# A change to a kernel

A Trainium2 kernel in Tile for eight cores. Each change is traced through the code before it is run; then its result is given, and at the end why.

## The inputs

From the reference program:

~~~python
D_MODEL = 1024
BATCH = 1
SEQ = 256
DEPTH = 2
GRID_W = 64
N_MEM = 256
HEAD_DIM = 64
NORM_EPS = 1e-6
MEM_HEADS = 4
MEM_DIM = MEM_HEADS * HEAD_DIM
MIX_DIM = D_MODEL - MEM_DIM
NA_HEADS = MIX_DIM // HEAD_DIM
NA_WIN_H = 8
NA_WIN_W = 16
NA_QBLK_W = 16
NA_KBLK_W = NA_QBLK_W + NA_WIN_W
NA_IN = 3 * MIX_DIM + MEM_DIM
GLA_HEADS = 4
GLA_DK = MIX_DIM // 2 // GLA_HEADS
GLA_DV = MIX_DIM // GLA_HEADS
GLA_GATE_RANK = 16
GLA_TAU = 16.0
GLA_CHUNK = 64
GLA_IN = 2 * GLA_HEADS * GLA_DK + 2 * MIX_DIM + 2 * GLA_GATE_RANK + MEM_DIM
N_GROUPS = 4
EXPERTS_PER_GROUP = 8
N_EXPERTS = N_GROUPS * EXPERTS_PER_GROUP
TOP_K = 2
EXPERT_FF = 512
MOE_BLOCK = 256
N_NA_LAYERS = (DEPTH + 1) // 2
N_GLA_LAYERS = DEPTH // 2
kernel_name = "hybrid_na_gla_hmoe_encoder"
_drawn_inputs = setup_float32
def setup_float32(seed: int = 0) -> dict:
    key = jax.random.key(0)
    ks = jax.random.split(key, 21)
    nrm = lambda k, shape, s: jax.random.normal(k, shape, jnp.float32) * s
    D = D_MODEL
    return {
        "x": nrm(ks[0], (BATCH, SEQ, D), 1.0),
        "mem": nrm(ks[1], (BATCH, N_MEM, D), 1.0),
        "mem_norm": 1.0 + nrm(ks[2], (D,), 0.02),
        "final_norm": 1.0 + nrm(ks[3], (D,), 0.02),
        "norm_mix": 1.0 + nrm(ks[4], (DEPTH, D), 0.02),
        "norm_ffn": 1.0 + nrm(ks[5], (DEPTH, D), 0.02),
        "w_mem_kv": nrm(ks[6], (DEPTH, D, 2 * MEM_DIM), D ** -0.5),
        "w_out": nrm(ks[7], (DEPTH, D, D), D ** -0.5),
        "na_w_in": nrm(ks[8], (N_NA_LAYERS, D, NA_IN), D ** -0.5),
        "na_rpb": nrm(ks[9], (N_NA_LAYERS, NA_HEADS, 2 * NA_WIN_H - 1, 2 * NA_WIN_W - 1), 0.1),
        "gla_w_in": nrm(ks[10], (N_GLA_LAYERS, D, GLA_IN), D ** -0.5),
        "gla_gate_up": nrm(ks[11], (N_GLA_LAYERS, 2, GLA_GATE_RANK, GLA_HEADS * GLA_DK), GLA_GATE_RANK ** -0.5),
        "gla_gate_bias": nrm(ks[12], (N_GLA_LAYERS, 2, GLA_HEADS * GLA_DK), 0.1),
        "gla_out_norm": 1.0 + nrm(ks[13], (N_GLA_LAYERS, GLA_DV), 0.02),
        "moe_w_group": nrm(ks[14], (DEPTH, D, N_GROUPS), D ** -0.5),
        "moe_b_group": nrm(ks[15], (DEPTH, N_GROUPS), 0.01),
        "moe_w_router": nrm(ks[16], (DEPTH, D, N_EXPERTS), D ** -0.5),
        "moe_b_router": nrm(ks[17], (DEPTH, N_EXPERTS), 0.01),
        "moe_w1": nrm(ks[18], (DEPTH, N_EXPERTS, D, EXPERT_FF), D ** -0.5),
        "moe_w3": nrm(ks[19], (DEPTH, N_EXPERTS, D, EXPERT_FF), D ** -0.5),
        "moe_w2": nrm(ks[20], (DEPTH, N_EXPERTS, EXPERT_FF, D), EXPERT_FF ** -0.5),
    }
def setup_float32(seed=0):
    import zlib
    import numpy as np
    out = dict(_drawn_inputs(seed))
    spreads = {}
    factors = {'mem_norm': 8.0,
     'final_norm': 27.043,
     'moe_b_group': 29.672,
     'na_rpb': 4.206,
     'gla_gate_up': 4.6,
     'gla_gate_bias': 8.0,
     'gla_out_norm': 31.44,
     'moe_b_router': 8.0,
     'norm_ffn': 2.672}
    for name, (base, spread) in spreads.items():
        noise = np.random.default_rng([zlib.crc32(name.encode()), seed]).standard_normal(out[name].shape)
        drawn = base * np.exp(spread * noise) if base else spread * noise
        out[name] = __import__('jax').numpy.asarray(drawn.astype(out[name].dtype))
    for name, factor in factors.items():
        out[name] = (out[name] * factor).astype(out[name].dtype)
    return out
def setup_inputs():
    return {k: jnp.asarray(v).astype(jnp.bfloat16) for k, v in setup_float32(0).items()}
~~~

## The kernel

This version passes the check below. Parts that the changes do not touch are left out, as marked.

~~~python
import numpy as np
from concourse import mybir
import concourse.bass as bass
A8 = ("core_a", "core_b", "hbm")
BF, F32, F16 = mybir.dt.bfloat16, mybir.dt.float32, mybir.dt.float16
AF = mybir.ActivationFunctionType
OP = mybir.AluOpType
X = mybir.AxisListType.X
G8 = [list(range(8))]
EPS = 1e-6
NEG = -30000.0
def input_shard_spec():
    return {
        "moe_w1": (None, A8, None, None),
        "moe_w3": (None, A8, None, None),
        "moe_w2": (None, A8, None, None),
        "w_out": (None, None, A8),
        "moe_w_group": (None, A8, None),
        "moe_w_router": (None, A8, None),
    }
def _consts():
    i = np.arange(128)
# ... lines 23 to 27 left out
    maskrev = np.concatenate([m[::-1], m[::-1]], 0)
    U = (i[:, None] < i[None, :]).astype(np.float32)
    iota = np.tile(np.arange(32, dtype=np.float32)[None, :] - 64.0, (128, 1))
    blk = (i[:, None] // 32 == np.arange(4)[None, :]).astype(np.float32)
    after = (c[None, :] >= i[:, None] % 64).astype(np.float32)
    before = (c[None, :] <= i[:, None] % 64).astype(np.float32)
    a = np.concatenate([ident, maskrev, ident[::-1]], 1)
    b = np.concatenate([U, iota, blk, after, before], 1)
    import ml_dtypes
    return a.astype(ml_dtypes.bfloat16), b.astype(ml_dtypes.bfloat16)
def kernel(tc, ins, outs):
    with tc.manual_schedule():
        _program(tc, ins, outs)
def _program(tc, ins, outs):
    nc = tc.nc
    V, S, P, T, SY = nc.vector, nc.scalar, nc.gpsimd, nc.tensor, nc.sync
    ET = mybir.EngineType
    ENGINES = [ET.PE, ET.Activation, ET.DVE, ET.SP, ET.Pool]
    SYNC = mybir.DependencyInfo(mybir.DependencyClass.Sync, mybir.DependencyReason.DATA)
    ca, cb = _consts()
    dca = nc.inline_tensor(ca, name="cst_a")
    dcb = nc.inline_tensor(cb, name="cst_b")
    with (
        tc.tile_pool(name="sb", bufs=1) as sb,
        tc.tile_pool(name="wt", bufs=4) as wt,
        tc.tile_pool(name="ps", bufs=8, space=bass.MemoryType.PSUM) as pp,
    ):
        def t(shape, dt, name, tag=None):
            return sb.tile(shape, dt, name=name, tag=tag or name)
        def ps(shape, dt, name):
            return pp.tile(shape, dt, name=name, tag="ps")
        wz = t([128, 512], BF, "wz")
        V.memset(wz[:], 0.0)
        def warm(n):
            w = ps([128, 512], F32, "w")
            for _ in range(n):
                T.matmul(w[:], wz[:, 0:128], wz[:], start=True, stop=True)
        xm = t([128, 2, 2, 1024], BF, "xm")
        x, mem = xm[:, 0], xm[:, 1]
        CA = t([128, 448], BF, "CA")
        CB = t([128, 292], BF, "CB")
        grow = t([40, 128], BF, "grow")
        xv = ins["x"][0].rearrange("(i p) d -> p i d", p=128)
        mv_ = ins["mem"][0].rearrange("(i p) d -> p i d", p=128)
        SY.dma_start(out=x[:, 0], in_=xv[:, 0])
        S.dma_start(out=CA[:, 0:320], in_=dca[:, :])
        S.preload_act_table_set("natural_log_exp_and_others")
        SY.dma_start(out=x[:, 1], in_=xv[:, 1])
        SY.dma_start(out=mem, in_=mv_)
        P.dma_start(out=grow[0:16, :], in_=ins["norm_mix"][:].rearrange("l (k p) -> (l k) p", p=128))
        P.dma_start(out=grow[16:32, :], in_=ins["norm_ffn"][:].rearrange("l (k p) -> (l k) p", p=128))
        P.dma_start(out=grow[32:40, :], in_=ins["mem_norm"][:].rearrange("(k p) -> k p", p=128))
        pid = SY.partition_id()
        pidv = V.partition_id()
        pidp = P.partition_id()
        pidt = T.partition_id()
        wq = t([128, 8, 128], BF, "wq")
        wkk = t([128, 8, 128], BF, "wkk")
        wv = t([128, 8, 128], BF, "wv")
        naw = ins["na_w_in"][0].rearrange("(k p) f -> p k f", p=128)
        mkw = ins["w_mem_kv"][:].rearrange("l (k p) f -> l p k f", p=128)
        hi6t = (pidt + 2) // 8
        mo = (pid % 2) * 128
        no = (pid % 6) * 128
        with tc.If(pid < 6) as cmp:
            SY.dma_start(out=wq[:], in_=naw[:, :, bass.ds(no, 128)])
            SY.dma_start(out=wkk[:], in_=naw[:, :, bass.ds(no + 768, 128)])
            SY.dma_start(out=wv[:], in_=naw[:, :, bass.ds(no + 1536, 128)])
        with cmp.Else():
            SY.dma_start(out=wq[:], in_=naw[:, :, bass.ds(mo + 2304, 128)])
            SY.dma_start(out=wkk[:], in_=mkw[0][:, :, bass.ds(mo, 128)])
            SY.dma_start(out=wv[:], in_=mkw[0][:, :, bass.ds(mo + 256, 128)])
        rb = t([128, 2, 256], BF, "rb")
        h0 = (pid % 6) * 2
        rp = ins["na_rpb"][:].flatten()
        for u in range(2):
            win_ = rp[bass.ds(h0 * 465 + (4 + u) * 31 - 48, 800)]
            win_ = bass.AP(win_.tensor, win_.offset, [[1, 64], [465, 2], [1, 256]])
            SY.dma_start(out=rb[64 * u:64 * u + 64], in_=win_)
        SY.dma_start(out=CB[:], in_=dcb[:, :])
        wo0 = t([128, 8, 128], BF, "wo0")
        SY.dma_start(out=wo0[:], in_=ins["w_out"][0].rearrange("(k p) f -> p k f", p=128))
        wrt = t([128, 2, 36], BF, "wrt")
        P.dma_start(out=wrt[:, :, 0:4], in_=ins["moe_w_group"][:].rearrange("l p f -> p l f"))
        P.dma_start(out=wrt[:, :, 4:36], in_=ins["moe_w_router"][:].rearrange("l p f -> p l f"))
        hdp = pidp // 2
        rbias = t([128, 2, 12], BF, "rbias")
        P.dma_start(out=rbias[:, :, 0:4], in_=ins["moe_b_group"][:].unsqueeze(0).to_broadcast([128, 2, 4]))
        P.dma_start(out=rbias[:, :, 4:12], in_=ins["moe_b_router"][:, bass.ds(hdp * 8, 8)].unsqueeze(0).to_broadcast([128, 2, 8]))
        ident = CA[:, 0:128]
        mask = CA[:, 128:192]
        Um = CB[:, 0:128]
        iota = CB[:, 128:160]
        blk = CB[:, 160:164]
        after, before = CB[:, 164:228], CB[:, 228:292]
        onesb = t([128, 128], BF, "onesb")
        MU = t([128, 2, 256], BF, "MU")
        W1, W3, W2 = {}, {}, {}
        flight = []
        DEPTH = 4
        def wload(dst, src, after=None):
            d = SY.dma_start(out=dst, in_=src)
            if after is not None:
                tc.add_manual_dep(d.ins, after.ins.name, SYNC, reason="load behind the exchange")
            if len(flight) >= DEPTH:
                tc.add_manual_dep(d.ins, flight[-DEPTH].name, SYNC, reason="bounded weight loads in flight")
            flight.append(d.ins)
        def load_experts(l, after=None):
            for nm, D in (("w1", W1), ("w3", W3)):
                for e in range(4):
                    D[l, e] = wt.tile([128, 8, 512], BF, name=nm)
                for h in range(4):
                    for e in range(4):
                        wsrc = ins["moe_" + nm][l, e].rearrange("(k p) f -> p k f", p=128)
                        wload(D[l, e][:, 2 * h:2 * h + 2], wsrc[:, 2 * h:2 * h + 2], after)
                        after = None
            for e in range(4):
                W2[l, e] = wt.tile([128, 4, 1024], BF, name="w2")
            for f0, f1, c0, c1 in ((0, 2, 0, 512), (2, 4, 0, 512), (0, 4, 512, 768), (0, 4, 768, 1024)):
                for e in range(4):
                    wsrc = ins["moe_w2"][l, e].rearrange("(k p) f -> p k f", p=128)
                    wload(W2[l, e][:, f0:f1, c0:c1], wsrc[:, f0:f1, c0:c1])
        load_experts(0)
        wl = t([128, 8, 640], BF, "wl")
        glw = ins["gla_w_in"][0].rearrange("(k p) f -> p k f", p=128)
        hd = pid // 2
        wmk = t([128, 8, 96], BF, "wmk", "wq")
        wload(wl[:, :, 0:96], glw[:, :, bass.ds(hd * 96, 96)])
        wload(wmk[:, :, 0:64], mkw[1][:, :, bass.ds(hd * 64, 64)])
        wload(wl[:, :, 96:192], glw[:, :, bass.ds(hd * 96 + 384, 96)])
        wload(wmk[:, :, 64:96], mkw[1][:, :, bass.ds(pid * 32 + 256, 32)])
        wload(wl[:, :, 544:608], glw[:, :, bass.ds(hd * 64 + 2336, 64)])
        wload(wl[:, :, 608:640], glw[:, :, 2304:2336])
        wo1 = t([128, 8, 128], BF, "wo1", "wo0")
        w1o = ins["w_out"][1]
        def load_mixer_kv(after):
            wload(wl[:, :, 192:448], glw[:, :, bass.ds(hd * 192 + 768, 256)], after)
            wload(wl[:, :, 448:544], glw[:, :, bass.ds(pid * 96 + 1536, 96)])
            wload(wo1[0:96, :, :], w1o[0:768, :].rearrange("(k p) f -> p k f", p=96))
            wload(wo1[96:128, :, :], w1o[768:1024, :].rearrange("(k p) f -> p k f", p=32))
        gub = t([64, 2, 96], BF, "gub")
        gu = t([64, 2, 96], F16, "gu")
        P.memset(gub[:], 0.0)
        pmx = [t([128, 10], BF, f"pmx{l}") for l in range(2)]
        for l in range(2):
            P.memset(pmx[l][:, 9:10], 0.0)
        for u in range(2):
            P.dma_start(out=gub[32 * u:32 * u + 16, 0, :], in_=ins["gla_gate_up"][0, 0, :, bass.ds(hdp * 96, 96)])
            P.dma_start(out=gub[32 * u + 16:32 * u + 32, 1, :], in_=ins["gla_gate_up"][0, 1, :, bass.ds(hdp * 96, 96)])
        gbb = t([1, 2, 96], BF, "gbb")
        P.dma_start(out=gbb[:], in_=ins["gla_gate_bias"][:, :, bass.ds(hdp * 96, 96)])
        onb = t([128, 96], BF, "onb")
        P.dma_start(out=onb[:], in_=ins["gla_out_norm"][:, bass.ds((pidp % 2) * 96, 96)].to_broadcast([128, 96]))
        P.memset(onesb[:], 1.0)
        P.memset(MU[:], 1.0)
        for ch in range(4):
            pu = slice(64 * (ch % 2), 64 * (ch % 2) + 64)
            P.tensor_copy(MU[pu, ch // 2, 64 * ch:64 * ch + 64], after[pu])
        fnb = t([128, 128], BF, "fnb")
        P.dma_start(out=fnb[:], in_=ins["final_norm"][bass.ds(pidp * 128, 128)].unsqueeze(0).to_broadcast([128, 128]))
        epst = t([128, 1], F32, "epst")
        V.memset(epst[:], EPS)
        onesf = t([128, 128], F32, "onesf")
        V.memset(onesf[:], 1.0)
        onesr = t([1, 256], BF, "onesr")
        V.memset(onesr[:], 1.0)
        V.memset(CA[:, 320:448], 0.0)
        identf = t([128, 128], F32, "identf")
        V.tensor_copy(identf[:], ident)
        warm(7)
        gT_ps = ps([128, 40], BF, "gT_ps")
        T.transpose(gT_ps[:], grow[:], ident[0:40, 0:40])
        gT = t([128, 40], F32, "gT")
        V.tensor_copy(gT[:], gT_ps[:])
        gmix0, gffn, gmem = gT[:, 0:8], (gT[:, 16:24], gT[:, 24:32]), gT[:, 32:40]
        hi6v = (pidv + 2) // 8
        junk = t([128, 1024], F32, "junk")
        junk2 = t([128, 256], F32, "junk2")
        ssq = t([128, 4], F32, "ssq")
        rs4 = t([128, 4], F32, "rs4")
        for i in range(2):
            S.activation(junk[:], x[:, i], AF.Square, accum_out=ssq[:, i:i + 1])
        XH = t([128, 2, 8, 256], F16, "XH")
        XL = t([128, 2, 8, 256], F16, "XL")
        def rsqrt(dst, src, n):
            S.activation(dst, src, AF.Ln, bias=epst[:], scale=1.0 / n)
            S.activation(dst, dst, AF.Exp, scale=-0.5)
        def hilo(k2, a, g, hi, lo):
            xp = ps([128, 2, 256], F32, "xp")
            for kk in range(2):
                k = 2 * k2 + kk
                for i in range(2):
                    T.matmul(xp[:, kk, 128 * i:128 * i + 128], a[:, i, 128 * k:128 * k + 128], ident, start=True, stop=True)
            for kk in range(2):
                k = 2 * k2 + kk
                S.activation(hi[:, k], xp[:, kk], AF.Copy, scale=g[:, k:k + 1])
            for kk in range(2):
                k = 2 * k2 + kk
                V.scalar_tensor_tensor(lo[:, k], xp[:, kk], g[:, k:k + 1], hi[:, k], OP.mult, OP.subtract)
        Js = t([128, 128], BF, "Js")
        V.tensor_copy(Js[:], CA[:, bass.ds(hi6v * 128 + 192, 128)])
        for k2 in range(4):
            hilo(k2, x, gmix0, XH[:, 0], XL[:, 0])
        for k2 in range(4):
            hilo(k2, mem, gmem, XH[:, 1], XL[:, 1])
        for i in range(2):
            S.activation(junk[:], mem[:, i], AF.Square, accum_out=ssq[:, 2 + i:3 + i])
        rsqrt(rs4[:], ssq[:], 1024)
        bias = t([128, 2, 2, 256], BF, "bias", "bias")
        for h in range(2):
            for qt in range(2):
                r0 = rb[:, h, 62 * (1 - qt):62 * (1 - qt) + 157]
                win = bass.AP(r0.tensor, r0.offset, [list(r0.ap[0]), [31, 4], [1, 64]])
                V.tensor_tensor(bias[:, h, qt].rearrange("p (a b) -> p a b", a=4), win,
                                mask.unsqueeze(1).to_broadcast([128, 4, 64]), OP.add)
        rsx, rsm = rs4[:, 0:2], rs4[:, 2:4]
        rss = t([128, 2], F32, "rss")
        V.tensor_copy(rss[:], rs4[:, bass.ds(hi6v * 2, 2)])
        def own(a, k, c0, c1):
            return a[:, bass.ds(hi6t, 1), k, c0:c1].rearrange("p a f -> p (a f)")
        q_ps = ps([128, 256], F32, "q_ps")
        for k in range(8):
            T.matmul(q_ps[:], wq[:, k], XH[:, 0, k], start=(k == 0), stop=False)
            T.matmul(q_ps[:], wq[:, k], XL[:, 0, k], start=False, stop=(k == 7))
        k_ps = ps([128, 256], F32, "k_ps")
        for k in range(8):
            T.matmul(k_ps[:], wkk[:, k], own(XH, k, 0, 256), start=(k == 0), stop=False)
            T.matmul(k_ps[:], wkk[:, k], own(XL, k, 0, 256), start=False, stop=(k == 7))
        v_ps = [ps([128, 128], F32, "v_ps") for i in range(2)]
        def v_proj(i):
            for k in range(8):
                T.matmul(v_ps[i][:], own(XH, k, 128 * i, 128 * i + 128), wv[:, k], start=(k == 0), stop=False)
                T.matmul(v_ps[i][:], own(XL, k, 128 * i, 128 * i + 128), wv[:, k], start=False, stop=(k == 7))
        v_proj(0)
        def bcrow(cols, name):
            p = ps([128, 256], F32, name + "_ps")
            for i in range(2):
                T.matmul(p[:, 128 * i:128 * i + 128], cols[:, i:i + 1].to_broadcast([128, 128]), identf[:], start=True, stop=True)
            return p
        bcs_ps = bcrow(rss[:], "bcs")
        bcx_ps = bcrow(rsx, "bcx")
        qT = t([128, 256], F32, "qT")
        kT = t([128, 256], F32, "kT")
        bcx = t([128, 256], F32, "bcx")
        bcs = t([128, 256], F32, "bcs")
        bcm = t([128, 256], F32, "bcm")
        v0 = t([128, 2, 128], F16, "v0")
        S.copy(bcs[:], bcs_ps[:])
        S.activation(bcx[:], bcx_ps[:], AF.Copy, scale=0.125)
        V.tensor_tensor(kT[:], k_ps[:], bcs[:], OP.mult)
        V.tensor_tensor(qT[:], q_ps[:], bcx[:], OP.mult)
        ident16 = t([128, 128], F16, "ident16")
        V.tensor_copy(ident16[:], ident)
        s_ps = [ps([128, 2, 256], F32, "s_ps") for h in range(2)]
        for h in range(2):
            hh = slice(64 * h, 64 * h + 64)
            for qt in range(2):
                T.matmul(s_ps[h][:, qt], qT[hh, 128 * qt:128 * qt + 128], kT[hh, :], start=True, stop=False)
                T.matmul(s_ps[h][:, qt], Js[:], bias[:, h, qt], start=False, stop=True)
        v_proj(1)
        nm = [t([128, 2], F32, f"nm{h}") for h in range(2)]
        sm = [t([128, 2], F32, f"sm{h}") for h in range(2)]
        pr_ = [t([128, 2, 256], F32, f"pr{h}") for h in range(2)]
        p16 = [t([128, 2, 256], F16, f"p16{h}") for h in range(2)]
        pt = [t([128, 2, 256], F16, f"pt{h}") for h in range(2)]
        for h in range(2):
            V.tensor_reduce(nm[h][:], s_ps[h][:], X, OP.max, negate=True)
        for h in range(2):
            for qt in range(2):
                S.activation(pr_[h][:, qt], s_ps[h][:, qt], AF.Exp, bias=nm[h][:, qt:qt + 1], accum_out=sm[h][:, qt:qt + 1])
            S.activation(v0[:, h], v_ps[h][:], AF.Copy, scale=rss[:, h:h + 1])
        def norm_transpose(h):
            V.reciprocal(sm[h][:], sm[h][:])
            for qt in range(2):
                V.tensor_scalar(p16[h][:, qt], pr_[h][:, qt], sm[h][:, qt:qt + 1], None, OP.mult)
            tp = [ps([128, 256], F16, "tp") for kt in range(2)]
            for kt in range(2):
                for qt in range(2):
                    T.transpose(tp[kt][:, 128 * qt:128 * qt + 128], p16[h][:, qt, 128 * kt:128 * kt + 128], ident16[:])
            S.copy(pt[h][:, 0], tp[0][:])
            V.tensor_copy(pt[h][:, 1], tp[1][:])
        o_ps = ps([128, 256], F32, "o_ps")
        def pv(h):
            hh = slice(64 * h, 64 * h + 64)
            for kt in range(2):
                T.matmul(o_ps[hh, :], v0[:, kt, hh], pt[h][:, kt], start=(kt == 0), stop=(kt == 1))
        norm_transpose(0)
        pv(0)
        norm_transpose(1)
        pv(1)
        att0 = t([128, 256], F16, "att0")
        S.copy(att0[:], o_ps[:])
        def allgather(dst, src, pat="R p f -> S p R f"):
            with tc.collective(replica_groups=G8, shared_outs=[dst[:]], sems=1) as cc:
                inc = cc.remote_dma_broadcast_einops(dst[:], src[:], remote_sem=cc.sems[0], repeat=pat)
                cc.wait_inc(cc.sems[0], inc, acquire=[dst[:]])
        def alltoall(dst, src, pat="R p S f -> S p R f"):
            with tc.collective(replica_groups=G8, shared_outs=[dst[:]], sems=1) as cc:
                inc = cc.remote_dma_broadcast_einops(dst[:], src[:], remote_sem=cc.sems[0], rearrange=pat)
                cc.wait_inc(cc.sems[0], inc, acquire=[dst[:]])
        att_all = t([128, 8, 256], F16, "att_all0", "XL")
        allgather(att_all, att0)
        xs = t([128, 2, 128], BF, "xs")
        V.tensor_copy(xs[:], x[:, :, bass.ds(pidv * 128, 128)])
        gslf = t([128, 4], F32, "gslf")
        V.tensor_copy(gslf[:, 0:1], gT[:, bass.ds(pidv + 16, 1)])
        V.tensor_copy(gslf[:, 1:2], gT[:, bass.ds(pidv + 24, 1)])
        V.tensor_copy(gslf[:, 2:3], gT[:, bass.ds(pidv + 8, 1)])
        gwr = t([128, 2, 36], F32, "gwr")
        for l in range(2):
            V.tensor_scalar(gwr[:, l], wrt[:, l], gslf[:, l:l + 1], None, OP.mult)
        def mixer_tail(l, att_all, wo, res, resT, yrecv, maps):
            pT = ps([128, 256], F32, "pT")
            pN = ps([128, 2, 128], F32, "pN")
            if l == 0:
                for i in range(2):
                    T.matmul(pT[:, 128 * i:128 * i + 128], xs[:, i], ident, start=(i == 0), stop=False, skip_group_check=True)
                T.matmul(pN[:].rearrange("p a b -> p (a b)"), ident, xs[:].rearrange("p a b -> p (a b)"), start=True, stop=False, skip_group_check=True)
            else:
                T.matmul(pT[:], identf[:], resT[:], start=True, stop=False, skip_group_check=True)
                T.matmul(pN[:].rearrange("p a b -> p (a b)"), identf[:], res[:].rearrange("p a b -> p (a b)"), start=True, stop=False, skip_group_check=True)
                for i in range(2):
                    for r in range(8):
                        T.matmul(pN[:, i], maps[:, r, 128 * i:128 * i + 128], yrecv[:, r], start=False, stop=False, skip_group_check=True)
            if l == 0:
                warm(6)
            for c in range(8):
                T.matmul(pT[:], wo[:, c], att_all[:, c], start=False, stop=(c == 7), skip_group_check=True)
            x1T = t([128, 256], F32, f"x1T{l}", "x1T0")
            sq = t([128, 256], F32, f"sq{l}", "Tsq")
            S.copy(x1T[:], pT[:])
            S.activation(sq[:], pT[:], AF.Square)
            for i in range(2):
                for c in range(8):
                    T.matmul(pN[:, i], att_all[:, c, 128 * i:128 * i + 128], wo[:, c], start=False, stop=(c == 7), skip_group_check=True)
                if i == 0:
                    lp = ps([128, 2, 37], F32, "lp")
                    for j in range(2):
                        T.matmul(lp[:, j, 1:37], x1T[:, 128 * j:128 * j + 128], gwr[:, l], start=True, stop=True)
                    for j in range(2):
                        T.matmul(lp[:, j, 0:1], sq[:, 128 * j:128 * j + 128], onesf[:, 0:1], start=True, stop=True)
                    pay = t([128, 8, 2, 13], F32, f"pay{l}", "Tpay")
                    V.tensor_copy(pay[:, :, :, 0:5].rearrange("p r j c -> p j r c"), lp[:, :, 0:5].unsqueeze(2).to_broadcast([128, 2, 8, 5]))
                    for j in range(2):
                        V.tensor_copy(pay[:, :, j, 5:13].rearrange("p (g u) e -> p g u e", u=2),
                                      lp[:, j, 5:37].rearrange("p (g e) -> p g e", g=4).unsqueeze(2).to_broadcast([128, 4, 2, 8]))
            x1 = t([128, 2, 128], F32, f"x1_{l}")
            x1h = t([128, 2, 128], F16, f"x1h{l}", "Tx1h")
            S.copy(x1h[:], pN[:])
            V.tensor_copy(x1[:], pN[:])
            pall = t([128, 8, 26], F32, f"pall{l}", "Tpall")
            xall = t([128, 8, 256], F16, f"xall{l}", "sh")
            with tc.collective(replica_groups=G8, shared_outs=[pall[:], xall[:]], sems=2) as cc:
                i0 = cc.remote_dma_broadcast_einops(pall[:], pay[:].rearrange("p r j c -> p r (j c)"), remote_sem=cc.sems[0], rearrange="R p S f -> S p R f")
                i1 = cc.remote_dma_broadcast_einops(xall[:], x1h[:].rearrange("p a b -> p (a b)"), remote_sem=cc.sems[1], repeat="R p f -> S p R f")
                cc.wait_inc(cc.sems[0], i0, acquire=[pall[:]])
                cc.wait_inc(cc.sems[1], i1, acquire=[xall[:]])
            return x1, x1h, x1T, pall, xall
        def route(l, pall):
            lg = t([128, 2, 13], F32, f"lg{l}", "Tlg")
            pv4 = pall[:].rearrange("p r (i c) -> p i c r", i=2)
            rst = t([128, 2], F32, f"rst{l}", "Trst")
            V.tensor_reduce(lg[:, :, 0], pv4[:, :, 0], X, OP.add)
            rsqrt(rst[:], lg[:, :, 0], 1024)
            V.tensor_reduce(lg[:, :, 1:13], pv4[:, :, 1:13], X, OP.add)
            L = t([128, 2, 12], F32, f"L{l}", "TL")
            for i in range(2):
                V.scalar_tensor_tensor(L[:, i], lg[:, i, 1:13], rst[:, i:i + 1], rbias[:, l], OP.mult, OP.add)
            gl, el = L[:, :, 0:4], L[:, :, 4:12]
            gmx = t([128, 2], F32, f"gmx{l}", "Tgmx")
            V.tensor_reduce(gmx[:], gl, X, OP.max)
            m8 = t([128, 2, 8], F32, f"m8{l}", "Tm8")
            for i in range(2):
                V.max(m8[:, i], el[:, i])
            sel = t([128, 2], F32, f"sel{l}", "Tsel")
            V.tensor_tensor(sel[:].unsqueeze(2), L[:, :, bass.ds(pidv // 2, 1)], gmx[:].unsqueeze(2), OP.is_ge)
            msk = t([128, 2, 8], F32, f"msk{l}", "Tmsk")
            ex = t([128, 2, 12], F32, f"ex{l}", "Tex")
            mk = t([128, 2, 4], BF, f"mk{l}", "Tmk")
            for i in range(2):
                V.scalar_tensor_tensor(mk[:, i], L[:, i, bass.ds((pidv % 2) * 4 + 4, 4)], m8[:, i, 1:2], sel[:, i:i + 1].to_broadcast([128, 4]), OP.is_ge, OP.mult)
            pos = ps([128, 3, 4], F32, "pos")
            T.matmul(pos[:, 0], Um, mk[:, 0], start=True, stop=True)
            T.matmul(pos[:, 1], Um, mk[:, 1], start=True, stop=False)
            T.matmul(pos[:, 1], onesb, mk[:, 0], start=False, stop=True)
            T.matmul(pos[:, 2], onesb, mk[:, 0], start=True, stop=False)
            T.matmul(pos[:, 2], onesb, mk[:, 1], start=False, stop=True)
            V.tensor_tensor(ex[:, :, 0:8], el, m8[:, :, 0:1].to_broadcast([128, 2, 8]), OP.subtract)
            V.tensor_tensor(ex[:, :, 8:12], gl, gmx[:].unsqueeze(2).to_broadcast([128, 2, 4]), OP.subtract)
            S.activation(ex[:], ex[:], AF.Exp)
            S.preload_act_table(AF.Silu)
            pm = pmx[l][:, 0:8].rearrange("p (i e) -> p i e", i=2)
            V.scalar_tensor_tensor(pm, mk[:], -64.0, pos[:, 0:2], OP.mult, OP.add)
            V.tensor_reduce(pmx[l][:, 8:9], pos[:, 2], X, OP.max)
            mall = t([128, 8, 10], BF, f"mall{l}", "Tmall")
            allgather(mall, pmx[l])
            Sx = t([128, 2, 128], F16, f"Sx{l}", "TSx")
            for i in range(2):
                V.tensor_tensor(Sx[:, i].rearrange("p (e s) -> p e s", e=4), pm[:, i].unsqueeze(2).to_broadcast([128, 4, 32]),
                                iota.unsqueeze(1).to_broadcast([128, 4, 32]), OP.is_equal)
            V.tensor_tensor(msk[:], el, m8[:, :, 1:2].to_broadcast([128, 2, 8]), OP.is_ge)
            V.tensor_tensor(ex[:, :, 0:8], ex[:, :, 0:8], msk[:], OP.mult)
            den = t([128, 2, 2], F32, f"den{l}", "Tden")
            V.tensor_reduce(den[:, :, 0], ex[:, :, 0:8], X, OP.add)
            V.tensor_reduce(den[:, :, 1], ex[:, :, 8:12], X, OP.add)
            tot = t([128, 2], F32, f"tot{l}", "Ttot")
            V.tensor_tensor(tot[:], den[:, :, 0], den[:, :, 1], OP.mult)
            V.reciprocal(tot[:], tot[:])
            rg = t([128, 2, 5], F16, f"rg{l}", "Trg")
            V.tensor_copy(rg[:, :, 0], rst[:])
            V.tensor_tensor(rg[:, :, 1:5], ex[:, :, bass.ds((pidv % 2) * 4, 4)], tot[:].unsqueeze(2).to_broadcast([128, 2, 4]), OP.mult)
            pf = t([128, 2, 4], F32, f"pf{l}", "Tpf")
            V.scalar_tensor_tensor(pf[:], mk[:], -512.0, pos[:, 0:2], OP.mult, OP.add)
            return Sx, rg, mall, pf
        def experts(l, Sx, rg, mall, pf, xall, behind, extra):
# ... lines 443 to 455 left out
            def up(W):
                dst = ps([128, 512], F32, "h")
                for k in range(8):
                    for e in range(4):
                        es = slice(32 * e, 32 * e + 32)
                        T.matmul(dst[es, :], xg[:, k, es], W[l, e][:, k], start=(k == 0), stop=(k == 7), tile_position=(0, 32 * e))
                return dst
            def gather():
                gp = [ps([128, 4, 128], F32, "gp") for _ in range(2)]
# ... lines 465 to 475 left out
            def hidden(between=lambda: None):
# ... lines 477 to 480 left out
                for hh in range(2):
                    ap_ = ps([128, 2, 128], F16, "ap_")
                    c0 = slice(256 * hh, 256 * hh + 256)
                    V.scalar_tensor_tensor(a2[:, c0], h3[:, c0], sv[:, 0:1], a1[:, c0], OP.mult, OP.mult)
                    for f in (2 * hh, 2 * hh + 1):
# ... lines 486 to 488 left out
            def down(yy, c0, c1):
                n, o = c0 // 512, c0 % 512
                for f in range(4):
                    for e in range(4):
                        es = slice(32 * e, 32 * e + 32)
                        T.matmul(yy[n][es, o:o + c1 - c0], aT[:, f, es], W2[l, e][:, f, c0:c1], start=(f == 0), stop=(f == 3), tile_position=(0, 32 * e), skip_group_check=True)
            def gated(dst, yy, c0, c1):
                n, o = c0 // 512, c0 % 512
                return V.tensor_scalar(dst[:, c0:c1], yy[n][:, o:o + c1 - c0], sv[:, 1:2], None, OP.mult)
            reg = []
            def read_counts():
                V.tensor_reduce(cg[:], mall[:, :, 8], X, OP.max)
                reg.append(nc.values_load(cg[0:1, 0:1], engines=ENGINES, min_val=0, max_val=256,
                                          skip_runtime_bounds_check_because="a count of the 256 tokens"))
                for i in range(2):
                    V.tensor_tensor(Sall[:, i].rearrange("p r (e s) -> p r e s", e=4), mall[:, :, 4 * i:4 * i + 4].unsqueeze(3).to_broadcast([128, 8, 4, 32]),
                                    iota.unsqueeze(1).unsqueeze(1).to_broadcast([128, 8, 4, 32]), OP.is_equal)
# ... lines 506 to 521 left out
            yrecv = t([128, 8, 128], F16, f"yrecv{l}", "XL")
            with tc.collective(replica_groups=G8, shared_outs=[yrecv[:]], sems=1) as cc:
                inc = cc.remote_dma_broadcast_einops(yrecv[:], ysb[:].rearrange("p (s f) -> p s f", s=8), remote_sem=cc.sems[0], rearrange="R p S f -> S p R f")
                cc.wait_inc(cc.sems[0], inc, acquire=[yrecv[:]])
            prm = t([128, 2, 4], F32, f"prm{l}", "Tprm")
            with tc.If(over > 32, preferred_fallthrough_block=False):
                V.memset(ysend[:], 0.0)
                V.tensor_scalar(prm[:], pf[:], 1.0, 448.0, OP.mult, OP.add)
                with tc.For_i(32, over, 32):
                    V.tensor_scalar(prm[:], prm[:], 1.0, -32.0, OP.mult, OP.add)
                    for i in range(2):
# ... lines 533 to 540 left out
                    for n in range(2):
                        nn = slice(512 * n, 512 * n + 512)
                        down(yy, 512 * n, 512 * n + 512)
                        gated(ysx, yy, 512 * n, 512 * n + 512)
# ... lines 545 to 553 left out
        def sum_natural(yx):
            p = ps([128, 2, 128], F32, "xn")
            for r in range(8):
                T.matmul(p[:].rearrange("p a b -> p (a b)"), ident16[:], yx[:, r].rearrange("p a b -> p (a b)"), start=(r == 0), stop=(r == 7))
            return p
        def extra0(yx):
            p = sum_natural(yx)
            V.tensor_tensor(x1[:], x1[:], p[:], OP.add)
            p = ps([128, 2, 128], F32, "xt")
            for i in range(2):
                for r in range(8):
                    T.matmul(p[:, i], yx[:, r, i], ident16[:], start=(r == 0), stop=(r == 7))
            V.tensor_tensor(x1T[:], x1T[:], p[:].rearrange("p a b -> p (a b)"), OP.add)
        def extra1(yx):
            p = sum_natural(yx)
            V.tensor_tensor(x3h[:], x3h[:], p[:], OP.add)
        x1, _, x1T, pall, xall = mixer_tail(0, att_all, wo0, None, None, None, None)
        warm(12)
        rt = route(0, pall)
# ... lines 573 to 584 left out
        for i in range(2):
            o = slice(128 * i, 128 * i + 128)
            S.activation(sq2[:, o], yT[i][:], AF.Square)
            gate = V.tensor_scalar(pay2[:].bitcast(F16)[:, o], yT[i][:], gslf[:, 2:3], None, OP.mult)
# ... lines 589 to 596 left out
        hall = t([128, 8, 130], F32, "hall", "sh")
        allgather(hall, pay2)
        bcm_ps = bcrow(rsm, "bcm")
        S.copy(bcm[0:64], bcm_ps[0:64])
# ... lines 601 to 632 left out
        def projT(p, cols, m, k0=0, k1=8):
            for k in range(k0, k1):
                T.matmul(p[0:m], wl[:, k, cols:cols + m], hT[k], start=(k == 0), stop=(k == 7))
# ... lines 636 to 652 left out
        C = t([96, 514], F32, "C")
# ... lines 654 to 674 left out
        def cview(off, dims):
            a = C[:]
            return bass.AP(a.tensor, a.offset + off, [list(a.ap[0])] + [list(z) for z in dims])
        def c4(ap):
            return ap.rearrange("p (a b) -> p a b", b=64)
        nref = t([96, 2, 3], F32, "nref")
        D = t([96, 2, 256], F32, "D", "Tbig2")
        DK = t([96, 2, 192], F32, "DK", "Tbig3")
        EQ = t([96, 2, 256], F32, "EQ", "junk")
        EK = t([96, 2, 256], F32, "EK", "xl")
# ... lines 685 to 690 left out
        at = ps([128, 2, 256], F32, "at")
        db = ps([128, 2, 64], F32, "db")
        so_, sq_, sc_ = {}, {}, {}
        for J in range(3):
            so_[0, J] = (0, 192, 320)[J]
            sq_[0, J] = slice(64 * (J + 1), 256)
            sc_[0, J] = slice(1 + 64 * (J + 1), 257)
            so_[1, J] = (0, 64, 192)[J]
            sq_[1, J] = slice(0, 64 * (J + 1))
            sc_[1, J] = slice(257, 257 + 64 * (J + 1))
        def stv(d, J):
            w = sq_[d, J].stop - sq_[d, J].start
            return st[:, d, so_[d, J]:so_[d, J] + w]
        def half(ch):
            return slice(64 * (ch % 2), 64 * (ch % 2) + 64)
        def scan(d):
            base = 1 + 256 * d
            if d == 0:
                V.tensor_tensor_scan(C[:, 1:257], az[:, 0], mz[:, 0], 0.0, OP.add, OP.subtract)
            else:
                V.tensor_tensor_scan(C[:, 258:514], mz[:, 1], az[:, 1], 0.0, OP.add, OP.subtract)
            V.tensor_scalar(nref[:, d], cview(64 + 257 * d, [[64, 3]]), 1.0 / 16, None, OP.mult)
            V.tensor_tensor(c4(D[:, d]), cview(base, [[64, 4], [1, 64]]), cview(32 + 257 * d, [[64, 4], [0, 64]]), OP.subtract)
            V.tensor_tensor(c4(DK[:, d]), cview(1 + 320 * d, [[64, 3], [1, 64]]), cview(64 + 257 * d, [[64, 3], [0, 64]]), OP.subtract)
        def decay(d):
            for J in range(3):
                S.activation(stv(d, J), C[:, sc_[d, J]], AF.Exp, bias=nref[:, d, J:J + 1], scale=-1.0 / 16)
            S.activation(DK[:, d], DK[:, d], AF.Exp, scale=1.0 / 16)
            S.activation(EK[:, d], D[:, d], AF.Exp, scale=1.0 / 16)
            S.activation(EQ[:, d], D[:, d], AF.Exp, scale=-1.0 / 16)
        def keys(d):
            (P if d == 0 else V).tensor_tensor(DK[:, d], DK[:, d], k1[:, 0:192] if d == 0 else k1[:, 64:256], OP.mult)
            P.tensor_tensor(EK[:, d], EK[:, d], k1[:], OP.mult)
        def queries(d):
            for J in range(3):
                V.tensor_tensor(stv(d, J), stv(d, J), q1[:, sq_[d, J]], OP.mult)
            if d == 1:
                keys(1)
            (P if d == 0 else V).tensor_tensor(EQ[:, d], EQ[:, d], q1[:], OP.mult)
        def scores(d):
            for J in range(3):
                T.matmul(at[half(J + d), (J + d) // 2, sq_[d, J]], DK[:, d, 64 * J:64 * J + 64], stv(d, J), start=True, stop=True)
            for ch in range(4):
                c0 = slice(64 * ch, 64 * ch + 64)
                dst = at[half(ch), ch // 2, c0] if d == 0 else db[half(ch), ch // 2, :]
                T.matmul(dst, EK[:, d, c0], EQ[:, d, c0], start=True, stop=True)
        scan(0)
        decay(0)
        V.tensor_scalar(mqT[:], mq_ps[0:64], 0.125, None, OP.mult)
        V.tensor_copy(k1[:], gk_ps[0:96])
        keys(0)
        scan(1)
        decay(1)
        queries(0)
        for qt in range(2):
            T.matmul(ms_ps[:, qt], mqT[:, 128 * qt:128 * qt + 128], mkT[:], start=True, stop=True)
        scores(0)
        queries(1)
        for i in range(2):
            S.activation(v1[:, i], gv_ps[:, i], AF.Copy, scale=rs1[:, i:i + 1])
        for i in range(2):
            V.tensor_scalar(eg[:, i], gg_ps[:, i], nrs[:, i:i + 1], 80.0, OP.mult, OP.min)
        V.tensor_reduce(nm1[:], ms_ps[:], X, OP.max, negate=True)
        V.tensor_tensor(nm1[:], nm1[:], rs1[:], OP.mult)
        scores(1)
        S.activation(eg[:], eg[:], AF.Exp)
        S.activation(eg[:], eg[:], AF.Ln, bias=1.0)
        S.activation(eg[:], eg[:], AF.Exp, scale=-1.0)
        for qt in range(2):
            S.activation(pr_[0][:, qt], ms_ps[:, qt], AF.Exp, bias=nm1[:, qt:qt + 1], scale=rs1[:, qt:qt + 1], accum_out=sm1[:, qt:qt + 1])
        P.tensor_tensor(eg[:], eg[:], onb[:].unsqueeze(1).to_broadcast([128, 2, 96]), OP.mult)
        AT = t([128, 2, 256], F16, "AT", "bias")
        tb = t([128, 2, 64], F16, "tb")
        for jt in range(2):
            V.scalar_tensor_tensor(AT[:, jt], at[:, jt], rs1[:, jt:jt + 1], MU[:, jt], OP.mult, OP.mult)
        for jt in range(2):
            V.scalar_tensor_tensor(tb[:, jt], db[:, jt], rs1[:, jt:jt + 1], before, OP.mult, OP.mult)
        for i in range(2):
            V.scalar_tensor_tensor(gg[:, i], gg_ps[:, i], rsq[:, i:i + 1], eg[:, i], OP.mult, OP.mult)
        V.reciprocal(sm1[:], sm1[:])
        for qt in range(2):
            V.tensor_scalar(p16[0][:, qt], pr_[0][:, qt], sm1[:, qt:qt + 1], None, OP.mult)
        go_ps = [ps([128, 192], F32, "go_ps") for i in range(2)]
        for i in range(2):
            for jt in range(2):
                T.matmul(go_ps[i][:], AT[:, jt, 128 * i:128 * i + 128], v1[:, jt], start=(jt == 0), stop=False, skip_group_check=True)
            for u in range(2):
                pu = slice(64 * u, 64 * u + 64)
                T.matmul(go_ps[i][pu, :], tb[pu, i], v1[pu, i], start=False, stop=(u == 1), skip_group_check=True)
        tp = ps([128, 2, 256], F16, "tp")
        for kt in range(2):
            for qt in range(2):
                T.transpose(tp[:, kt, 128 * qt:128 * qt + 128], p16[0][:, qt, 128 * kt:128 * kt + 128], ident16[:])
        so = t([128, 2], F32, "so")
        for i in range(2):
            S.activation(junk2[:, 0:192], go_ps[i][:], AF.Square, scale=rs1[:, i:i + 1], accum_out=so[:, i:i + 1])
        ro = t([128, 2], F32, "ro")
        rsqrt(ro[:], so[:], 192)
        V.tensor_copy(pt[0][:], tp[:])
        mo_ps = ps([128, 256], F32, "mo_ps")
        for kt in range(2):
            T.matmul(mo_ps[96:128], mv[:, kt], pt[0][:, kt], start=(kt == 0), stop=(kt == 1), tile_position=(0, 96))
        mx = t([128, 2, 96], F16, "mx")
        for i in range(2):
            V.scalar_tensor_tensor(mx[:, i], go_ps[i][:, bass.ds((pidv % 2) * 96, 96)], ro[:, i:i + 1], gg[:, i], OP.mult, OP.mult)
        att1 = t([128, 256], F16, "att1", "att0")
        mt_ps = ps([128, 256], F16, "mt_ps")
        for i in range(2):
            T.transpose(mt_ps[0:96, 128 * i:128 * i + 128], mx[:, i], ident16[:])
        S.copy(att1[96:128], mo_ps[96:128])
        V.tensor_copy(att1[0:96], mt_ps[0:96])
        att_all = t([128, 8, 256], F16, "att_all1", "xm")
        allgather(att_all, att1)
        _, x3h, _, pall, xall = mixer_tail(1, att_all, wo1, x1, x2T, yrecv, maps)
        warm(12)
        rt = route(1, pall)
        yrecv, maps = experts(1, *rt, xall, lambda last: None, extra1)
        yn = [ps([128, 128], F32, "yn") for i in range(2)]
        for i in range(2):
            T.matmul(yn[i][:], ident16[:], x3h[:, i], start=True, stop=False)
        pay4 = [t([128, 65], F32, f"pay4{i}", ("Tpay", "pay41")[i]) for i in range(2)]
        for i in range(2):
            for r in range(8):
                T.matmul(yn[i][:], maps[:, r, 128 * i:128 * i + 128], yrecv[:, r], start=False, stop=(r == 7))
            S.activation(junk2[:, 128 * i:128 * i + 128], yn[i][:], AF.Square, accum_out=pay4[i][:, 64:65])
            V.tensor_tensor(pay4[i][:, 0:64].bitcast(F16), yn[i][:], fnb[:], OP.mult)
        fall = [t([128, 8, 65], F32, f"fall{i}", ("sh", "C")[i]) for i in range(2)]
        with tc.collective(replica_groups=G8, shared_outs=[fall[0][:], fall[1][:]], sems=2) as cc:
            inc = [cc.remote_dma_broadcast_einops(fall[i][:], pay4[i][:], remote_sem=cc.sems[i], repeat="R p f -> S p R f") for i in range(2)]
            for i in range(2):
                cc.wait_inc(cc.sems[i], inc[i], acquire=[fall[i][:]])
        s4 = t([128, 2], F32, "s4")
        r4 = t([128, 2], F32, "r4")
        ob = t([128, 2, 1024], BF, "ob", "xl")
        for i in range(2):
            V.tensor_reduce(s4[:, i:i + 1], fall[i][:][:, :, 64], X, OP.add)
            rsqrt(r4[:, i:i + 1], s4[:, i:i + 1], 1024)
        def scaled(eng, i, c0, c1):
            dst = ob[:, i, 128 * c0:128 * c1].rearrange("p (r c) -> p r c", c=128)
            src = fall[i][:].bitcast(F16)[:, c0:c1, 0:128]
            if eng is S:
                S.activation(dst, src, AF.Copy, scale=r4[:, i:i + 1])
            else:
                eng.tensor_scalar(dst, src, r4[:, i:i + 1], None, OP.mult)
        def store(eng, i, c0, c1):
            eng.dma_start(out=outs[0][0, 128 * i:128 * i + 128, 128 * c0:128 * c1], in_=ob[:, i, 128 * c0:128 * c1])
        scaled(V, 0, 0, 4)
        store(SY, 0, 0, 4)
        scaled(V, 0, 4, 8)
        store(SY, 0, 4, 8)
        scaled(S, 1, 6, 8)
        scaled(V, 1, 0, 4)
        store(SY, 1, 0, 4)
        scaled(V, 1, 4, 6)
        store(S, 1, 4, 8)
~~~

## The check

Each version is built for the chip and then run in the instruction-level simulator with its race detector on. The run must end, and the outputs must be finite and agree with the reference within bounds. A version can fail by a data race, a semaphore race, a deadlock, NaN or inf, wrong values, a read of memory that it has not written, or a refusal by the build. The simulator fills memory that was never written with NaN and refuses most reads of bytes that still belong to an earlier tile. Tile gives a tile its slot at its first write; tiles of one tag take their slots in the order in which the code first writes them, while other ready work may be reordered; a deadlock over slots is found when the kernel is built.

## Change 1, to the kernel above

~~~diff
--- before.py
+++ after.py
@@ -106,7 +106,7 @@
             SY.dma_start(out=rb[64 * u:64 * u + 64], in_=win_)
         SY.dma_start(out=CB[:], in_=dcb[:, :])
         wo0 = t([128, 8, 128], BF, "wo0")
-        SY.dma_start(out=wo0[:], in_=ins["w_out"][0].rearrange("(k p) f -> p k f", p=128))
+        SY.dma_start(out=wo0[:], in_=ins["w_out"][0].rearrange("(p k) f -> p k f", k=8))
         wrt = t([128, 2, 36], BF, "wrt")
         P.dma_start(out=wrt[:, :, 0:4], in_=ins["moe_w_group"][:].rearrange("l p f -> p l f"))
         P.dma_start(out=wrt[:, :, 4:36], in_=ins["moe_w_router"][:].rearrange("l p f -> p l f"))
@@ -163,8 +163,7 @@
         def load_mixer_kv(after):
             wload(wl[:, :, 192:448], glw[:, :, bass.ds(hd * 192 + 768, 256)], after)
             wload(wl[:, :, 448:544], glw[:, :, bass.ds(pid * 96 + 1536, 96)])
-            wload(wo1[0:96, :, :], w1o[0:768, :].rearrange("(k p) f -> p k f", p=96))
-            wload(wo1[96:128, :, :], w1o[768:1024, :].rearrange("(k p) f -> p k f", p=32))
+            wload(wo1[:], w1o.rearrange("(p k) f -> p k f", k=8))
         gub = t([64, 2, 96], BF, "gub")
         gu = t([64, 2, 96], F16, "gu")
         P.memset(gub[:], 0.0)
@@ -317,16 +316,16 @@
         pv(1)
         att0 = t([128, 256], F16, "att0")
         S.copy(att0[:], o_ps[:])
-        def allgather(dst, src, pat="R p f -> S p R f"):
+        def allgather(dst, src, pat="R p f -> S p R f", sizes=None):
             with tc.collective(replica_groups=G8, shared_outs=[dst[:]], sems=1) as cc:
-                inc = cc.remote_dma_broadcast_einops(dst[:], src[:], remote_sem=cc.sems[0], repeat=pat)
+                inc = cc.remote_dma_broadcast_einops(dst[:], src[:], remote_sem=cc.sems[0], repeat=pat, sizes=sizes)
                 cc.wait_inc(cc.sems[0], inc, acquire=[dst[:]])
         def alltoall(dst, src, pat="R p S f -> S p R f"):
             with tc.collective(replica_groups=G8, shared_outs=[dst[:]], sems=1) as cc:
                 inc = cc.remote_dma_broadcast_einops(dst[:], src[:], remote_sem=cc.sems[0], rearrange=pat)
                 cc.wait_inc(cc.sems[0], inc, acquire=[dst[:]])
         att_all = t([128, 8, 256], F16, "att_all0", "XL")
-        allgather(att_all, att0)
+        allgather(att_all, att0, "R (q k) f -> S (R q) k f", {"k": 8})
         xs = t([128, 2, 128], BF, "xs")
         V.tensor_copy(xs[:], x[:, :, bass.ds(pidv * 128, 128)])
         gslf = t([128, 4], F32, "gslf")
@@ -800,7 +799,11 @@
         S.copy(att1[96:128], mo_ps[96:128])
         V.tensor_copy(att1[0:96], mt_ps[0:96])
         att_all = t([128, 8, 256], F16, "att_all1", "xm")
-        allgather(att_all, att1)
+        with tc.collective(replica_groups=G8, shared_outs=[att_all[0:96], att_all[96:128]], sems=2) as cc:
+            parts = [slice(0, 96), slice(96, 128)]
+            inc = [cc.remote_dma_broadcast_einops(att_all[z], att1[z], remote_sem=cc.sems[n], repeat="R (q k) f -> S (R q) k f", sizes={"k": 8}) for n, z in enumerate(parts)]
+            for n, z in enumerate(parts):
+                cc.wait_inc(cc.sems[n], inc[n], acquire=[att_all[z]])
         _, x3h, _, pall, xall = mixer_tail(1, att_all, wo1, x1, x2T, yrecv, maps)
         warm(12)
         rt = route(1, pall)
~~~

### Trace

**Step 1. The diff, hunk by hunk.**
- Hunk 1: the load of `wo0` [128, 8, 128] BF takes rows as `"(p k) f -> p k f", k=8` in place of `"(k p) f -> p k f", p=128`. Tile, tag and queue are unchanged.
- Hunk 2: in `load_mixer_kv`, two loads of `wo1` (partitions 0:96 and 96:128) become one load of all 128 partitions. `wo1` keeps tag `wo0`, and `flight` gets one entry fewer.
- Hunk 3: `allgather` gains `sizes=None`, passed to the broadcast helper. The layer-0 gather uses `"R (q k) f -> S (R q) k f"` with k = 8, into `att_all0` (tag `XL`).
- Hunk 4: the layer-1 gather becomes a collective with two semaphores and two broadcasts, for partitions 0:96 and 96:128 of `att1` and of `att_all1` (tag `xm`).

No PSUM tile, pool or tile size changes.

**Step 2. Does the layer-0 contraction still pair the same features?**
The consumer is `T.matmul(pT[:], wo[:, c], att_all[:, c], ...)`, which contracts over partition p for each c. The sum covers every feature when slot (p, c) holds the same feature in both operands.

In the weight, `wo0[p, k]` is now row 8p + k. The source shard is [1024, 128], so p = 128.

In the gather, `att0` has 128 partitions, so q has size 16. Source partition 8q + k of rank R goes to destination partition 16R + q, slot k. That source is global feature 128R + 8q + k. The weight at partition 16R + q, slot k is row 8(16R + q) + k = 128R + 8q + k, which is equal.
- R = 0, q = 0, k = 0: feature 0, weight row 0.
- R = 3, q = 5, k = 2: feature 384 + 42 = 426. Partition 53, slot 2 is row 426.
- R = 7, q = 15, k = 7: feature 1023. Partition 127, slot 7 is row 1023.

Each (p, c) occurs once. The `pN` matmuls use `att_all[:, c, 128 * i:128 * i + 128]` with the same `wo[:, c]`, so they close on the same equality. The token axis f stays at 256.

**Step 3. Does rank R still own features 128R to 128R + 127 in layer 0?**
`no = (pid % 6) * 128` gives ranks 0 to 5 the rows 128R. Ranks 6 and 7 take `mo = (pid % 2) * 128` of the memory heads, which sit at 768 + 128(R - 6) = 128R. The numbering holds across the If.

**Step 4. Layer 1, where a rank's 128 partitions are 96 + 32.**
A single gather would place rank R's memory features at 128R + 96, which the row order of `w_out[1]` does not do. The diff splits them.

First part: 96 source partitions give q = 12. Destination partition 12R + q, slot k has weight row 8(12R + q) + k = 96R + 8q + k. The source is mixer feature 96R + 8q + k, since head `pid // 2` and half `(pidv % 2) * 96` give 192(R // 2) + 96(R % 2) = 96R. For R = 7, q = 11, k = 7 the partition is 95 and the row 767.

Second part: 32 partitions give q = 4. Destination 96 + 4R + q has row 8(96 + 4R + q) + k = 768 + 32R + 8q + k. The source is memory feature 32R + 8q + k, because `wmk[:, :, 64:96]` takes values at `pid * 32 + 256`. R = 0 begins at row 768; R = 4, q = 1, k = 3 gives row 907 on both sides; R = 7 ends at row 1023. The pairing is exact and all 128 partitions are filled.

**Step 5. Does every byte of `att_all` get written before it is read?**
Layer 0: eight ranks times 16 partitions times 8 slots times 256 covers the tile. Layer 1: 8 × 12 = 96 and 8 × 4 = 32 partitions cover it. The waits `cc.wait_inc(cc.sems[n], inc[n], acquire=[att_all[z]])` acquire both slices before `mixer_tail(1, ...)` is traced. No NaN remains in a gap.

**Step 6. Can one part's arrival satisfy the other part's wait?**
Broadcast n uses `remote_sem=cc.sems[n]` and the wait uses `cc.sems[n]` with `inc[n]`. The Trainium skill warns, under DMA, that two transfers in flight on one semaphore can pass a wait early; here each has its own. The destinations are disjoint in partitions, and ranks are disjoint inside each part. The suspicion is closed by the paired indices.

**Step 7. Are the reused slots safe?**
`att_all1` takes the slot of `xm`, and both parts are declared in `shared_outs`, so a peer's write is announced for both slices. Both are parts of one tile, so tag order is the same as before. `att_all0` remains the next user of `XL`, with `shared_outs=[dst[:]]`. The sources are complete: `att1[96:128]` comes from `S.copy` and `att1[0:96]` from `V.tensor_copy`, both before the collective.

**Step 8. `wo1` and the bounded load chain.**
`wload(wo1[:], ...)` writes after `wo0`'s last readers in `mixer_tail(0)`, as the slot release requires; its first write stays behind the two `wl` loads. `flight[-DEPTH]` names an older load on the same queue: for this one, the fourth before it. Dependences only point backwards, so one entry fewer adds no cycle. The call site of `load_mixer_kv` is left out; its argument is unchanged.
Sizes agree: 1024 × 128 elements into [128, 8, 128], with the rows of one partition a contiguous 2 KiB.

**Step 9. Is the transfer legal in SBUF?**
The Trainium skill warns that an SBUF-side DMA pattern whose non-leading dimension steps whole partitions mis-addresses. Does `(q k)` force that on the source? Read as q, then k, then f, the source visits partitions 0, 1, 2, ... in order, which is the plain walk [128, 256]. The destination walk is 16 partitions, 8 slots, 256 elements, with only dim 0 stepping partitions. Both walks are expressible with partitions on dim 0 and visit elements in the same order; the 12- and 4-partition parts likewise. DMA touches no PSUM here, and F16 to F16 is no cast.
Whether the helper merges (q k) that way, and accepts R inside the destination's partition group, is not printed. This stays a residual risk, not a finding.

**Step 10. Names.**
`parts`, `n`, `z` and `inc` are assigned before use. The other `allgather` calls (`mall`, `hall`) keep the default pattern with `sizes=None`.

**Step 11. Weighing.**
The index algebra agrees in both layers, coverage is complete, and semaphores and slots are paired. The riskiest new access is the layer-1 scatter into `att_all[z]`; it is closed by `wload(wo1[:], w1o.rearrange("(p k) f -> p k f", k=8))` matching 8p + k, and by the two waits. What remains is the helper's lowering of a regrouped partition axis, which could give a build refusal or mis-addressing. The forecast is a pass.

Verdict before the run: it passes the check (chance of passing: 73 in 100).

### Result

The version passed the check.

## Why change 1 passed

A near version read memory that it had not written, or went out of bounds:

~~~text
concourse.bass_interp.WorkerFailure: Worker process crashed during simulation: 1 (exit code 1), 2 (exit code 1), 3 (exit code 1), 4 (exit code 1), 5 (exit code 1), 6 (exit code 1), 7 (exit code 1), 8 (exit code 1)
Worker 1 raised ValueError: wo1_219: access pattern [[16384, 8], [1, 12288]] at element offset 0, with 2-byte elements, spans bytes [0, 24576) of each partition, counted from the tensor's first byte there, but the tensor's bytes there are [0, 2048). On trn2 a run past the end does not wrap into the next partition: it lands on whatever is allocated after the tensor in the same one. Keep the access inside the tensor, or allocate one tensor that covers the whole range
[cut]
~~~

From that version to this one:

~~~diff
--- before.py
+++ after.py
@@ -164,6 +164,5 @@
             wload(wl[:, :, 192:448], glw[:, :, bass.ds(hd * 192 + 768, 256)], after)
             wload(wl[:, :, 448:544], glw[:, :, bass.ds(pid * 96 + 1536, 96)])
-            wload(wo1[:].rearrange("(c q) k f -> c q k f", c=8)[:, 0:12], w1o[0:768, :].rearrange("(c q k) f -> c q k f", c=8, k=8))
-            wload(wo1[:].rearrange("(c q) k f -> c q k f", c=8)[:, 12:16], w1o[768:1024, :].rearrange("(c q k) f -> c q k f", c=8, k=8))
+            wload(wo1[:], w1o.rearrange("(p k) f -> p k f", k=8))
         gub = t([64, 2, 96], BF, "gub")
         gu = t([64, 2, 96], F16, "gu")
@@ -801,5 +800,9 @@
         V.tensor_copy(att1[0:96], mt_ps[0:96])
         att_all = t([128, 8, 256], F16, "att_all1", "xm")
-        allgather(att_all, att1, "R (q k) f -> S (R q) k f", {"k": 8})
+        with tc.collective(replica_groups=G8, shared_outs=[att_all[0:96], att_all[96:128]], sems=2) as cc:
+            parts = [slice(0, 96), slice(96, 128)]
+            inc = [cc.remote_dma_broadcast_einops(att_all[z], att1[z], remote_sem=cc.sems[n], repeat="R (q k) f -> S (R q) k f", sizes={"k": 8}) for n, z in enumerate(parts)]
+            for n, z in enumerate(parts):
+                cc.wait_inc(cc.sems[n], inc[n], acquire=[att_all[z]])
         _, x3h, _, pall, xall = mixer_tail(1, att_all, wo1, x1, x2T, yrecv, maps)
         warm(12)
~~~

The rule is in the message and in the Trainium skill's DMA page: an SBUF-side pattern takes its partitions from dim 0 alone, and a later step runs on inside one partition.

The near version loaded `wo1[:].rearrange("(c q) k f -> c q k f", c=8)[:, 0:12]`. One partition of `wo1` is 8 × 128 = 1024 elements, 2048 bytes. Splitting the partition axis gave dim 0 a step of 16 × 1024 = 16384 with count 8, and folded 12 partitions into one run of 12 × 1024 = 12288 elements. That is the message's `[[16384, 8], [1, 12288]]`: 24576 bytes where 2048 exist. The companion `[:, 12:16]` load has the same form; the message shown, at element offset 0, names only the first.

`wload(wo1[:], w1o.rearrange("(p k) f -> p k f", k=8))` splits only the DRAM rows; `wo1` keeps one plain partition dim. That load fixes row 8p + k at partition p, slot k, so the gather must follow. The two broadcasts do: 96R + 8q + k lands at partition 12R + q, and 768 + 32R + 8q + k at 96 + 4R + q. Each matches its weight row, so the contraction keeps every feature, and separate `cc.sems[n]` with `acquire=[att_all[z]]` order the later reads.

On a chip. No chip run of this version is shown, and a pass in the simulator leaves that open.

The trace in hindsight. Steps 2 and 4 decided it: both operands hold row 8p + k at partition p, slot k, and step 5 closed coverage with 8 × 12 = 96 and 8 × 4 = 32. Step 9 named the rule that broke the near version but applied it only to the gathers; step 8 checked the `wo1` sizes without it. Step 9's open doubt, whether the helper accepts `(q k)` and `(R q)`, is settled for the build and the simulator. Step 8 noted the left-out call of `load_mixer_kv`; step 4 took the memory-value path partly through left-out lines.

To carry over. When a layout change regroups the partition axis of an SBUF tile in a DMA, write out the pattern's steps and confirm that only dim 0 steps partitions; then check that both matmul operands hold the same feature at each partition and slot.
